# A change to a kernel

A Trainium2 kernel in raw Bass. Each change is traced through the code before it is run; then its result is given, and at the end why.

## The inputs

From the reference program:

~~~python
D_MODEL = 1024
BATCH = 1
SEQ = 1024
DEPTH = 1
N_HEADS = 8
HEAD_DIM = 64
ATTN_WIDTH = N_HEADS * HEAD_DIM
IDX_HEADS = 8
IDX_DIM = 64
INDEX_TOPK_MAX = 256
CONV_WIDTH = 512
CONV_GROUPS = 8
CONV_K = 3
N_BRANCHES = 2
D_FF = 2816
FFN_CONV_K = 3
Q_BLOCK = 64
EPS = 1e-6
kernel_name = "hybrid_gated_dsa_shortconv_convffn"
SPLIT_SIZES = (
    ATTN_WIDTH,
    ATTN_WIDTH,
    ATTN_WIDTH,
    IDX_HEADS * IDX_DIM,
    IDX_DIM,
    IDX_HEADS,
    CONV_WIDTH,
    CONV_WIDTH,
    CONV_WIDTH,
    N_BRANCHES * D_MODEL,
)
IN_COLS = sum(SPLIT_SIZES)
_drawn_inputs = setup_inputs
def setup_inputs(seed: int = 0) -> dict:
    key = jax.random.key(seed)
    ks = jax.random.split(key, 16)
    f32 = jnp.float32
    def nrm(k, shape, scale):
        return jax.random.normal(k, shape, f32) * scale
    return {
        "x": jax.random.normal(ks[0], (BATCH, SEQ, D_MODEL), f32),
        "norm_mix_g": 1.0 + nrm(ks[1], (DEPTH, D_MODEL), 0.02),
        "w_in": nrm(ks[2], (DEPTH, D_MODEL, IN_COLS), D_MODEL ** -0.5),
        "b_gate": nrm(ks[3], (DEPTH, N_BRANCHES * D_MODEL), 0.02),
        "w_attn_out": nrm(ks[4], (DEPTH, ATTN_WIDTH, D_MODEL), ATTN_WIDTH ** -0.5),
        "conv_w": nrm(ks[5], (DEPTH, CONV_K, CONV_WIDTH), CONV_K ** -0.5),
        "w_conv_out": nrm(ks[6], (DEPTH, CONV_WIDTH, D_MODEL), CONV_WIDTH ** -0.5),
        "w_o": nrm(ks[7], (DEPTH, D_MODEL, D_MODEL), D_MODEL ** -0.5),
        "norm_ffn_g": 1.0 + nrm(ks[8], (DEPTH, D_MODEL), 0.02),
        "w_up": nrm(ks[9], (DEPTH, D_MODEL, 2 * D_FF), D_MODEL ** -0.5),
        "ffn_conv_w": nrm(ks[10], (DEPTH, FFN_CONV_K, 2 * D_FF), FFN_CONV_K ** -0.5),
        "w_down": nrm(ks[11], (DEPTH, D_FF, D_MODEL), D_FF ** -0.5),
        "norm_final_g": 1.0 + nrm(ks[12], (D_MODEL,), 0.02),
    }
def setup_inputs(seed=0):
    import zlib
    import numpy as np
    out = dict(_drawn_inputs(seed))
    spreads = {}
    factors = {'b_gate': 8.0, 'norm_ffn_g': 4.434, 'norm_final_g': 2.894}
    for name, (base, spread) in spreads.items():
        noise = np.random.default_rng([zlib.crc32(name.encode()), seed]).standard_normal(out[name].shape)
        drawn = base * np.exp(spread * noise) if base else spread * noise
        out[name] = __import__('jax').numpy.asarray(drawn.astype(out[name].dtype))
    for name, factor in factors.items():
        out[name] = (out[name] * factor).astype(out[name].dtype)
    return out
~~~

## The kernel

This version passes the check below. Parts that the changes do not touch are left out, as marked.

~~~python
from contextlib import ExitStack, contextmanager
import numpy as np
import concourse.bass as bass
from concourse import mybir
P = 128
D = 1024
S = 1024
DT = D // P
ST = S // P
NH = 8
HD = 64
PT_ = NH * HD // P
# ... lines 13 to 18 left out
HALF = 512
# ... lines 20 to 23 left out
C_IKW = 0
C_IQ = 1
C_CONV = 5
# ... lines 27 to 31 left out
C_AO = 49
C_WO = 53
C_FF = 61
N_CHUNKS = 127
T_GMIX, T_GFFN, T_GFIN, T_BIAS = 0, 8, 16, 24
T_CONV = 40
T_FCONV = T_CONV + 3 * CT
N_CONST = T_FCONV + 3 * 2 * FT
# ... lines 40 to 42 left out
MASKED = -1e30
def mask_at(t):
    return P * t * (t + 1) // 2
def wide(w):
    return w // PT_ >= 4
def s_names(w):
    return [("s", w, 0), ("s", w, 1)] if wide(w) else [("s", w)]
# ... lines 50 to 56 stand in the diff
        order += [("gc", 2 * j), ("gc", 2 * j + 1), ("co", 2 * j), ("co", 2 * j + 1)]
    order += [("q", p) for p in range(PT_)] + [("k", p) for p in range(PT_)]
    order += [("v", 0)]
    for p in range(1, PT_):
        order += [("v", p), ("vt", p - 1)]
    order += [("ga", 0), ("vt", PT_ - 1)] + [("ga", e) for e in range(1, DT)]
    order += s_names(0) + s_names(1)
    for w in range(PAIRS + 1):
        t, p = divmod(w, PT_)
        a, b = (pt_names(w) if w < PAIRS else []), (s_names(w + 2) if w + 2 < PAIRS else [])
        order += a[:1] + b[:1] + a[1:] + b[1:]
        if w >= 1:
            order += [("o", w - 1)]
# ... lines 70 to 77 stand in the diff
    order += ["n2_sum", "n2_bc"]
    return {name: n for n, name in enumerate(order)}
def build(nc, xT, wts, consts, outT, bc_dram, ga_dram):
    f32, f32r = mybir.dt.float32, mybir.dt.float32r
# ... lines 82 to 84 left out
    scale = float(HD) ** -0.5
    iw_scale = float(NH) ** -0.5 * float(HD) ** -0.5
    KB = 1024
    base = 16512
    X = base
    Q = X + 64 * KB
    M = Q + 80 * KB
    W = M + 18 * KB
    G = W + 28 * KB
    Z = G + 8 * KB
    def at(name, shape, dt, where):
        return nc.alloc_sbuf_tensor_at(name, [P, *shape], dt, offset=where)
    w_raw = at("w_raw", [3, 8, P], f32, W)
    w_hi = at("w_hi", [2, 8, P], f32r, W + 12 * KB)
    w_lo = at("w_lo", [2, 8, P], f32r, W + 20 * KB)
    stage = at("stage", [2, S], f32, G)
    const = at("const", [N_CONST], f32, Z)
    ident = at("ident", [P], f32, Z + 1024)
    ones = at("ones", [P], f32, Z + 1536)
    small = at("small", [64], f32, Z + 2048)
    iw_tok = at("iw_tok", [ST, NH], f32, Z + 2304)
    negmax = at("negmax", [4], f32, Z + 2560)
# ... lines 107 to 123 stand in the diff
    cv_hi = at("cv_hi", [CT, S], f32r, Q + 48 * KB)
    cv_lo = at("cv_lo", [CT, S], f32r, Q + 64 * KB)
    q_raw = at("q_raw", [PT_, S], f32, Q)
    k_hi = at("k_hi", [PT_, S], f32r, Q + 16 * KB)
    k_lo = at("k_lo", [PT_, S], f32r, Q + 32 * KB)
# ... lines 129 to 136 left out
    pt_hi = at("pt_hi", [2, ST, 2, P], f32r, X + 32 * KB)
    pt_lo = at("pt_lo", [2, ST, 2, P], f32r, X + 48 * KB)
    at_hi = at("at_hi", [PT_, S], f32r, X + 32 * KB)
    at_lo = at("at_lo", [PT_, S], f32r, X + 48 * KB)
    gate_in = at("gate_in", [2, 2, S], f32, M)
# ... lines 142 to 152 stand in the diff
        def sem(name):
            return ctx.enter_context(nc.semaphore(name))
        const_in = sem("const_in")
        x_loaded = [sem(f"x_loaded{d}") for d in range(DT)]
        w_loaded = [sem(f"w_loaded{s}") for s in range(3)]
        w_hi_done, w_lo_done = sem("w_hi_done"), sem("w_lo_done")
        out_ready = sem("out_ready")
        evacuated = [sem(f"evacuated{i}") for i in range(4)]
# ... lines 161 to 168 stand in the diff
        topk_step, mask_done = sem("topk_step"), sem("mask_done")
        conv_step, conv_hi_done, conv_lo_done = sem("conv_step"), sem("conv_hi_done"), sem("conv_lo_done")
        gc_done, co_copied, bc_done = sem("gc_done"), sem("co_copied"), sem("bc_done")
        bc_stored = [sem("bc_stored0"), sem("bc_stored1")]
        ga_stored = [sem("ga_stored0"), sem("ga_stored1")]
        k_staged, k_lo_done, v_staged, v_lo_done = sem("k_staged"), sem("k_lo_done"), sem("v_staged"), sem("v_lo_done")
        qs_hi_done, qs_lo_done = sem("qs_hi_done"), sem("qs_lo_done")
        first_max_done = sem("first_max_done")
        exp_done, recip_done = sem("exp_done"), sem("recip_done")
        rc_widened, at_scaled = sem("rc_widened"), sem("at_scaled")
# ... lines 179 to 193 stand in the diff
            return evacuated[U[name] % 4]
        def logits_of(w, a):
            n = (w // PT_ + 1) * P
            return (("s", w, a), slice(0, n)) if wide(w) else (("s", w), slice(a * HALF, a * HALF + n))
# ... lines 198 to 217 left out
        def _(sp):
            def load_chunk(c, lap=None):
                if c >= 3:
                    sp.wait_ge(w_lo_done, c - 2 + (0 if lap is None else 12 * lap))
                src = wts[c] if lap is None else wts[ds(c + 12 * lap, 1)].rearrange("a p n -> p (a n)")
# ... lines 223 to 230 stand in the diff
                    for e in (2 * j, 2 * j + 1):
                        sp.wait_ge(bc_done, e + 1)
                        sp.dma_start(bc_dram[e], conv_c[:, 2 + e % 2]).then_inc(bc_stored[e % 2], 16)
                e = c - (C_GA + 5)
                if 0 <= e < DT:
                    wait_evacuated(sp, ("ga", e))
                    sp.dma_start(ga_dram[e], stage[:, e % 2]).then_inc(ga_stored[e % 2], 16)
            wait_evacuated(sp, s_names(PAIRS - 1)[-1])
            for n in range(2):
                sp.wait_ge(bc_stored[n], 16 * DT // 2)
                sp.wait_ge(ga_stored[n], 16 * DT // 2)
            for e in range(DT):
                if e >= 2:
                    sp.wait_ge(merged, e - 1)
                sp.dma_start(gate_in[:, e % 2, 0], ga_dram[e]).then_inc(gate_loaded[e % 2], 16)
                sp.dma_start(gate_in[:, e % 2, 1], bc_dram[e]).then_inc(gate_loaded[e % 2], 16)
                if e == 1:
                    sp.wait_ge(at_scaled, ST)
                    for d in range(DT):
                        sp.dma_start(h[:, d], xT[d]).then_inc(x_loaded[d], 16)
            for c in range(C_AO + 5, C_FF + 6):
                load_chunk(c)
            with sp.Fori(0, 5) as i:
# ... lines 254 to 261 stand in the diff
        def _(pe):
            def take_pair(name, more=0, laps=0):
                if U[name] >= 4:
                    pe.wait_ge(evacuated[U[name] % 4], U[name] // 4 + laps)
            def three(out, w_h, w_l, x_h, x_l, first, last):
                nc.tensor.matmul(out, w_h, x_h, start=first, stop=False)
                nc.tensor.matmul(out, w_h, x_l, start=False, stop=False)
                return nc.tensor.matmul(out, w_l, x_h, start=False, stop=last)
            def product(name, slot, blocks, x_h, x_l, each_k=None):
                for half in range(2):
                    cols = slice(half * HALF, (half + 1) * HALF)
                    for n, b in enumerate(blocks):
                        if each_k is not None and half == 0:
                            each_k(n)
                        last = three(psum(name)[:, cols], w_hi[:, slot, b], w_lo[:, slot, b],
                                     x_h(n)[:, cols], x_l(n)[:, cols], n == 0, n == len(blocks) - 1)
                last.then_inc(out_ready, 1)
            def chunk(c, names, x_h, x_l, each_k=None, lap=None, laps_psum=0):
                pe.wait_ge(w_lo_done, c + 1 + (0 if lap is None else 12 * lap))
                per = 8 // len(names)
# ... lines 282 to 312 stand in the diff
            last.then_inc(out_ready, 1)
            for s in ik_copied:
                pe.wait_ge(s, 16)
            for t in range(2, ST):
                for hh in range(NH):
# ... lines 318 to 324 stand in the diff
                        last = three(psum(name)[:, cols], iq_hi[r, p, q], iq_lo[r, p, q],
# ... lines 326 to 332 stand in the diff
                chunk(C_GROUP + 3 * j + 2, [("co", 2 * j), ("co", 2 * j + 1)],
                      lambda k: cv_hi[:, k], lambda k: cv_lo[:, k],
                      each_k=(lambda k: pe.wait_ge(conv_lo_done, k + 1)) if j == 0 else None)
            for p in range(PT_):
                chunk(C_Q + p, [("q", p)], *from_xn())
            for p in range(PT_):
                chunk(C_K + p, [("k", p)], *from_xn())
            def v_transposes(p):
                take_pair(("vt", p))
                wait_evacuated(pe, ("v", p))
                for t in range(ST):
                    last = nc.tensor.transpose(psum(("vt", p))[:, t * P:(t + 1) * P],
# ... lines 345 to 354 left out
            def logits(w, a):
# ... lines 356 to 362 left out
                for k0 in range(0, (t + 1) * P, HALF):
                    k1 = min(k0 + HALF, (t + 1) * P)
                    last = three(psum(name)[:, c.start + k0:c.start + k1],
# ... lines 366 to 369 left out
            def transpose_probs(w, a):
# ... lines 371 to 375 left out
                for kb in range(w // PT_ + 1):
                    last = nc.tensor.transpose(psum(name)[:, c0 + kb * P:c0 + (kb + 1) * P],
# ... lines 378 to 380 left out
            def probs_times_v(w):
# ... lines 382 to 385 left out
                for kb in range(t + 1):
                    last = three(psum(("o", w))[:, 0:2 * P], v_hi[:, kb, p * P:(p + 1) * P],
# ... lines 388 to 391 left out
            def reciprocals(t):
# ... lines 393 to 395 left out
                for p in range(PT_):
                    last = nc.tensor.transpose(psum(name)[:, p * P:(p + 1) * P], rc_wide[:, t % 2, p], ident[:])
# ... lines 398 to 418 left out
            for j in range(4):
                chunk(C_AO + j, [("ao", 2 * j), ("ao", 2 * j + 1)], lambda k: at_hi[:, k], lambda k: at_lo[:, k],
                      each_k=(lambda k: pe.wait_ge(at_lo_done, k + 1)) if j == 0 else None)
# ... lines 422 to 445 stand in the diff
            def split(c, lap=None):
                act.wait_ge(w_loaded[c % 3], 16 * (c // 3 + 1) + (0 if lap is None else 64 * lap))
# ... lines 448 to 483 stand in the diff
                    name, n = ("dots", t, hh), (t + 1) * P
                    wait_output(act, name)
                    if n_dots >= 2:
# ... lines 487 to 492 stand in the diff
            for n in range(3 * CT):
                p, which = divmod(n, 3)
                wait_output(act, ("conv", n))
                if n == 0:
                    act.wait_ge(score_step, n_dots)
                A.copy((conv_h, conv_c, conv_b)[which][:, p], psum(("conv", n))[:]).then_inc(freed(("conv", n)), 1)
# ... lines 499 to 536 left out
            def v_split(p):
                wait_output(act, ("vt", p))
                src = psum(("vt", p))[:].rearrange("p (t c) -> p t c", c=P)
# ... lines 540 to 583 left out
            def probs_hi(name):
                w, src, place = transposed(name)
# ... lines 586 to 589 left out
            def outputs(w):
# ... lines 591 to 593 left out
                cols = slice(t * P, (t + 1) * P)
# ... lines 595 to 621 left out
            for e in range(DT):
                act.wait_ge(merged, e + 1)
                A.copy(mg_hi[:, e], stage[:, e % 2]).then_inc(mg_hi_done, 1)
# ... lines 625 to 629 left out
                    act.wait_ge(mg_lo_done, DT)
            for d in range(DT):
                after_c = C_WO + d
# ... lines 633 to 646 stand in the diff
                groups = g + 2 * j
                for m in range(4):
                    if not first and m in (1, 3):
                        act.wait_ge(u_lo_done, 2 * groups - 1 + m // 2)
                    if not first and m in (0, 2):
# ... lines 652 to 669 stand in the diff
                for n in range(2):
                    g = 1 + n
                    ffn_group(g, C_FF + 4 + 6 * n, i=i)
                    ffn_hi(g, 1, g + 2 * i, i)
                    for k in range(2):
                        wait_output(act, ("dn", n, 4 * k + 3), 24 * i)
                        c = C_FF + 8 + 6 * n + k
# ... lines 677 to 686 stand in the diff
            def lo(c, lap=None):
                pool.wait_ge(w_hi_done, c + 1 + (0 if lap is None else 12 * lap))
                G_.tensor_tensor(w_lo[:, c % 2], w_raw[:, c % 3], w_hi[:, c % 2].bitcast(f32),
                                 ALU.subtract).then_inc(w_lo_done, 1)
            G_.memset(ident[:], 0.0).then_inc(ident_zero, 1)
            G_.memset(ones[:], 1.0).then_inc(fixed_ready, 1)
            G_.memset(mask[:, 0:mask_at(2)], 0.0).then_inc(ident_zero, 1)
# ... lines 694 to 696 left out
            for t in range(2):
                diag = mask[:, mask_at(t) + t * P:mask_at(t + 1)]
                last = G_.affine_select(out=diag, in_=diag, compare_op=ALU.is_ge, fill=MASKED, base=0,
                                        pattern=[[-1, P]], channel_multiplier=1)
# ... lines 701 to 706 stand in the diff
                G_.affine_select(out=diag, in_=diag, compare_op=ALU.is_ge, fill=ACAUSAL, base=0,
                                 pattern=[[-1, P]], channel_multiplier=1).then_inc(causal_done, 1)
            for c in range(C_CONV + 2, C_GROUP + 4):
                lo(c)
                if c in (C_CONV + 10, C_CONV + 13, C_GROUP + 2):
                    for p in {C_CONV + 10: (0,), C_CONV + 13: (1,), C_GROUP + 2: (2, 3)}[c]:
                        pool.wait_ge(conv_hi_done, p + 1)
                        G_.tensor_tensor(cv_lo[:, p], conv_b[:, p], cv_hi[:, p].bitcast(f32),
                                         ALU.subtract).then_inc(conv_lo_done, 1)
# ... lines 716 to 754 left out
            def scale_outputs(t):
# ... lines 756 to 759 left out
                G_.tensor_tensor(x, x, rc_tok[:, t % 2], ALU.mult).then_inc(at_scaled, 1)
# ... lines 761 to 763 left out
                    scale_outputs(t - 1)
            scale_outputs(ST - 1)
            for c in range(C_AO + 2, C_FF + 6):
# ... lines 767 to 773 stand in the diff
            with pool.Fori(0, 5) as i:
                for n in range(2):
                    g = 1 + n
                    for m in range(6):
                        lo(C_FF + 6 + 6 * n + m, i)
                        if m == 2:
# ... lines 780 to 785 stand in the diff
            steps = {}
            def step(s, ins):
                steps[s.name] = steps.get(s.name, 0) + 1
                ins.then_inc(s, 1)
                dve.wait_ge(s, steps[s.name])
            def accumulate(n, d):
                dve.wait_ge(square_done, DT * n + d + 1)
                if DT * n + d:
                    dve.wait_ge(acc_done, DT * n + d)
# ... lines 795 to 800 left out
            def norm_rms(n):
# ... lines 802 to 808 left out
                V.tensor_copy(t, v).then_inc(var_done, 1)
                dve.wait_ge(sqrt_done, n + 1)
# ... lines 811 to 813 left out
                step(newton, V.tensor_scalar(t, t, -0.5, 1.5, ALU.mult, ALU.add))
                step(newton, V.tensor_tensor(y, y, t, ALU.mult))
                if n == 0:
                    dve.wait_ge(fixed_ready, 3)
# ... lines 818 to 859 stand in the diff
                score = mask[:, mask_at(t):mask_at(t + 1)]
                n = (t + 1) * P
                for hh in range(NH):
# ... lines 863 to 871 left out
            def topk_rounds(t, rounds):
                score = mask[:, mask_at(t):mask_at(t + 1)]
                first = 2 * done_rounds[0]
# ... lines 875 to 918 left out
            def masked_max(w, a):
                t = w // PT_
                n = (t + 1) * P
                name, cols = logits_of(w, a)
# ... lines 923 to 933 left out
            def probs_lo(name):
                w, src, place = transposed(name)
# ... lines 936 to 962 left out
            for e in range(DT):
# ... lines 964 to 967 left out
                V.tensor_tensor(stage[:, e % 2], psum(("ao", e))[:], gate_in[:, e % 2, 0],
                                ALU.mult).then_inc(freed(("ao", e)), 1)
                wait_evacuated(dve, ("ao", e))
                V.tensor_tensor(stage[:, e % 2], stage[:, e % 2], gate_in[:, e % 2, 1], ALU.add).then_inc(merged, 1)
# ... lines 972 to 974 left out
            def add_to_h(name, e, more=0):
                wait_output(dve, name, more)
                V.tensor_tensor(h[:, e], psum(name)[:], h[:, e], ALU.add).then_inc(freed(name), 1)
            for e in range(DT):
# ... lines 979 to 1004 stand in the diff
                conv_taps(g, 0, groups, i)
                conv_taps(g, 1, groups, i)
                gate_times_value(g, 0, groups, i)
                conv_taps(g, 2, groups, i)
# ... lines 1009 to 1016 left out
            for e in range(DT):
                add_to_h(("dn", FT // 2 - 1, e), e)
                if e:
                    accumulate(2, e - 1)
# ... lines 1021 to 1033 stand in the diff
    ikw = np.zeros((D, P), w_in.dtype)
    ikw[:, 0:HD] = w_in[:, IK0:IK0 + HD]
    ikw[:, HD:HD + NH] = w_in[:, IW0:IW0 + NH]
    out = [cols(ikw, 0)]
# ... lines 1038 to 1049 left out
    def up(g):
        return [cols(w_up, c) for a in range(2) for c in ((2 * g + a) * P, FF + (2 * g + a) * P)]
# ... lines 1052 to 1084 left out
~~~

## The check

Each version is built for the chip and then run in the instruction-level simulator with its race detector on. The run must end, and the outputs must be finite and agree with the reference within bounds. A version can fail by a data race, a semaphore race, a deadlock, NaN or inf, wrong values, a read of memory that it has not written, or a refusal by the build. The simulator fills memory that was never written with NaN and refuses most reads of bytes that still belong to an earlier tile.

## Change 1, to the kernel above

~~~diff
--- before.py
+++ after.py
@@ -50,7 +50,7 @@
 def pt_names(w):
     return [("pt", w, 0), ("pt", w, 1)] if wide(w) else [("pt", w)]
 def tickets():
-    order = ["n0_sum", "n0_bc", "ikw", *[("iq", p) for p in range(PT_)], "iw_tok"]
+    order = ["ikw", ("iq", 0), "n0_sum", ("iq", 1), "n0_bc", ("iq", 2), ("iq", 3), "iw_tok"]
     order += [("dots", t, h) for t in range(2, ST) for h in range(NH)]
     order += [("conv", n) for n in range(3 * CT)]
     for j in range(4):
@@ -70,8 +70,7 @@
         if w >= 1 and p == 0:
             order += [("sums", t - 1)]
     order += [("ao", e) for e in range(DT)] + [("wo", e) for e in range(DT)]
-    order += ["n1_sum", "n1_bc"]
-    order += [("up", 0, m) for m in range(4)]
+    order += [("up", 0, 0), "n1_sum", ("up", 0, 1), "n1_bc", ("up", 0, 2), ("up", 0, 3)]
     for g in range(1, FT // 2):
         order += [("up", g, m) for m in range(4)] + [("dn", g - 1, e) for e in range(DT)]
     order += [("dn", FT // 2 - 1, e) for e in range(DT)]
@@ -107,17 +106,18 @@
     sums = at("sums", [2, NH], f32, Z + 2592)
     top8 = at("top8", [8], f32, Z + 2656)
     recips = at("recips", [2, NH], f32, Z + 2688)
+    nrm_acc = at("nrm_acc", [S], f32, Z + 3 * KB)
     xn_hi = at("xn_hi", [DT, S], f32r, X)
     xn_lo = at("xn_lo", [DT, S], f32r, X + 32 * KB)
     x_in = at("x_in", [DT, S], f32, Q)
-    nrm_acc = at("nrm_acc", [S], f32, Q + 64 * KB)
-    nrm_diag = at("nrm_diag", [ST, P], f32, Q + 68 * KB)
-    nrm_x = at("nrm_x", [2, S], f32, Q + 72 * KB)
-    iq_hi = at("iq_hi", [PT_, S], f32r, Q)
-    iq_lo = at("iq_lo", [PT_, S], f32r, Q + 16 * KB)
-    ik_hi = at("ik_hi", [S], f32r, Q + 32 * KB)
-    ik_lo = at("ik_lo", [S], f32r, Q + 36 * KB)
-    rel = at("rel", [2, S], f32, Q + 40 * KB)
+    nrm_diag = [at("nrm_diag0", [ST, P], f32, M + 2 * KB), at("nrm_diag1", [ST, P], f32, Q + 60 * KB)]
+    rrms = [at("rrms0", [S], f32, M + 6 * KB), at("rrms1", [S], f32, Q + 56 * KB)]
+    iq_raw = at("iq_raw", [2, S], f32, M + 10 * KB)
+    iq_hi = at("iq_hi", [PT_, S], f32r, Q + 32 * KB)
+    iq_lo = at("iq_lo", [PT_, S], f32r, Q + 48 * KB)
+    ik_hi = at("ik_hi", [S], f32r, Q + 64 * KB)
+    ik_lo = at("ik_lo", [S], f32r, Q + 68 * KB)
+    rel = at("rel", [2, S], f32, Q + 72 * KB)
     conv_h = at("conv_h", [CT, S], f32, Q)
     conv_c = at("conv_c", [CT, S], f32, Q + 16 * KB)
     conv_b = at("conv_b", [CT, S], f32, Q + 32 * KB)
@@ -142,11 +142,13 @@
     mg_hi = at("mg_hi", [DT, S], f32r, Q)
     mg_lo = at("mg_lo", [DT, S], f32r, Q + 32 * KB)
     h = at("h", [DT, S], f32, X)
-    xm_hi = at("xm_hi", [DT, S], f32r, Q)
-    xm_lo = at("xm_lo", [DT, S], f32r, Q + 32 * KB)
-    ff_t = at("ff_t", [4, S], f32, M)
-    u_hi = at("u_hi", [2, 2, S], f32r, X + 32 * KB)
-    u_lo = at("u_lo", [2, 2, S], f32r, X + 48 * KB)
+    xm_hi = at("xm_hi", [DT, S], f32r, X + 32 * KB)
+    xm_lo_parts = [at("xm_lo0", [4, S], f32r, Q + 64 * KB), at("xm_lo1", [4, S], f32r, M)]
+    up_out = at("up_out", [2, S], f32, Q)
+    ff_t = at("ff_t", [4, S], f32, Q + 8 * KB)
+    u_hi = at("u_hi", [2, 2, S], f32r, Q + 24 * KB)
+    u_lo = at("u_lo", [2, 2, S], f32r, Q + 40 * KB)
+    result = at("result", [DT, S], f32, Q)
     ctx = ExitStack()
     with ctx:
         pair = [ctx.enter_context(nc.psum_tensor(f"pair{i}", [P, S], f32)) for i in range(4)]
@@ -161,8 +163,10 @@
         fixed_ready, ident_zero = sem("fixed_ready"), sem("ident_zero")
         square_done, acc_done, newton = sem("square_done"), sem("acc_done"), sem("newton")
         var_done, sqrt_done, diag_done = sem("var_done"), sem("sqrt_done"), sem("diag_done")
-        scaled_done, norm_hi, norm_lo = sem("scaled_done"), sem("norm_hi"), sem("norm_lo")
-        ik_hi_done, iw_copied = sem("ik_hi_done"), sem("iw_copied")
+        gained_hi, gained_lo = sem("gained_hi"), sem("gained_lo")
+        x_scaled, xn_hi_done, xn_lo_done = sem("x_scaled"), sem("xn_hi_done"), sem("xn_lo_done")
+        idx_scaled, idx_lo_done = sem("idx_scaled"), sem("idx_lo_done")
+        ik_hi_done = sem("ik_hi_done")
         ik_copied = [sem("ik_hi_copied"), sem("ik_lo_copied")]
         iq_hi_done = sem("iq_hi_done")
         score_step, causal_done = sem("score_step"), sem("causal_done")
@@ -179,15 +183,20 @@
         pt_hi_done, at_hi_done, at_lo_done = sem("pt_hi_done"), sem("at_hi_done"), sem("at_lo_done")
         gate_loaded = [sem("gate_loaded0"), sem("gate_loaded1")]
         merged, mg_hi_done, mg_lo_done = sem("merged"), sem("mg_hi_done"), sem("mg_lo_done")
-        tap2_done, tap1_done = sem("tap2_done"), sem("tap1_done")
+        first_up_copied, first_up_scaled = sem("first_up_copied"), sem("first_up_scaled")
+        tap2_done, tap1_done, tap0_done = sem("tap2_done"), sem("tap1_done"), sem("tap0_done")
         silu_done, ff_done, u_hi_done, u_lo_done = sem("silu_done"), sem("ff_done"), sem("u_hi_done"), sem("u_lo_done")
-        out_scaled = sem("out_scaled")
+        result_gained = sem("result_gained")
+        result_scaled = {"dve": sem("result_scaled_dve"), "pool": sem("result_scaled_pool")}
         out_stored = [sem("out_stored0"), sem("out_stored1")]
         block = ctx.enter_context(nc.Block())
         def wait_output(eng, name, more=0):
             eng.wait_ge(out_ready, U[name] + 1 + more)
         def wait_evacuated(eng, name, laps=0):
             eng.wait_ge(evacuated[U[name] % 4], U[name] // 4 + 1 + laps)
+        def xm_lo(k):
+            return xm_lo_parts[k // 4][:, k % 4]
+        result_of = {"dve": [0, 1, 3, 4, 6, 7], "pool": [2, 5]}
         def psum(name):
             return pair[U[name] % 4]
         def freed(name):
@@ -223,8 +232,10 @@
                 sp.dma_start(w_raw[:, c % 3].rearrange("p a b -> p (a b)"), src).then_inc(w_loaded[c % 3], 16)
             sp.dma_start(const[:], consts).then_inc(const_in, 16)
             for d in range(DT):
+                if d < 2:
+                    load_chunk(d)
                 sp.dma_start(x_in[:, d], xT[d]).then_inc(x_loaded[d], 16)
-            for c in range(C_AO + 5):
+            for c in range(2, C_AO + 5):
                 load_chunk(c)
                 j, at_end = divmod(c - (C_GROUP + 2 + 5), 3)
                 if at_end == 0 and 0 <= j < 4:
@@ -254,8 +265,9 @@
                 for n in range(12):
                     load_chunk(C_FF + 6 + n, i)
             for d in range(DT):
-                sp.wait_ge(out_scaled, d + 1)
-                sp.dma_start(outT[d], nrm_x[:, d % 2]).then_inc(out_stored[d % 2], 16)
+                who = "dve" if d in result_of["dve"] else "pool"
+                sp.wait_ge(result_scaled[who], result_of[who].index(d) + 1)
+                sp.dma_start(outT[d], result[:, d]).then_inc(out_stored[d % 2], 16)
             for n in range(2):
                 sp.wait_ge(out_stored[n], 16 * DT // 2)
         @block.tensor
@@ -282,31 +294,45 @@
                 for n, name in enumerate(names):
                     take_pair(name, laps=laps_psum)
                     product(name, c % 2, range(n * per, (n + 1) * per), x_h, x_l, each_k)
-            def norm(n):
-                a, b = f"n{n}_sum", f"n{n}_bc"
-                take_pair(a)
+            def norm_sum(n):
+                name = f"n{n}_sum"
+                take_pair(name)
                 if n == 0:
                     pe.wait_ge(fixed_ready, 3)
                 pe.wait_ge(acc_done, DT * (n + 1))
                 for t in range(ST):
-                    last = nc.tensor.matmul(psum(a)[:, t:t + 1], nrm_acc[:, t * P:(t + 1) * P], ones[:, 0:1],
+                    last = nc.tensor.matmul(psum(name)[:, t:t + 1], nrm_acc[:, t * P:(t + 1) * P], ones[:, 0:1],
                                             start=True, stop=True)
                 last.then_inc(out_ready, 1)
-                take_pair(b)
+            def norm_spread(n):
+                name = f"n{n}_bc"
+                take_pair(name)
                 pe.wait_ge(diag_done, n + 1)
                 for half in range(2):
-                    last = nc.tensor.matmul(psum(b)[:, half * HALF:(half + 1) * HALF], ones[:],
-                                            nrm_diag[:, 4 * half:4 * half + 4].rearrange("p a b -> p (a b)"),
+                    last = nc.tensor.matmul(psum(name)[:, half * HALF:(half + 1) * HALF], ones[:],
+                                            nrm_diag[min(n, 1)][:, 4 * half:4 * half + 4].rearrange("p a b -> p (a b)"),
                                             start=True, stop=True)
                 last.then_inc(out_ready, 1)
             def from_xn():
                 return (lambda k: xn_hi[:, k]), (lambda k: xn_lo[:, k])
-            norm(0)
-            chunk(C_IKW, ["ikw"], *from_xn(), each_k=lambda k: pe.wait_ge(norm_lo, k + 1))
-            for p in range(PT_):
+            for k in range(DT):
+                pe.wait_ge(gained_lo, k + 1)
+                for n, name in enumerate(("ikw", ("iq", 0))):
+                    if k == 0:
+                        pe.wait_ge(w_lo_done, n + 1)
+                    for half in range(2):
+                        cols = slice(half * HALF, (half + 1) * HALF)
+                        last = three(psum(name)[:, cols], w_hi[:, n, k], w_lo[:, n, k],
+                                     xn_hi[:, k, cols], xn_lo[:, k, cols], k == 0, k == DT - 1)
+                    if k == DT - 1:
+                        last.then_inc(out_ready, 1)
+            norm_sum(0)
+            chunk(C_IQ + 1, [("iq", 1)], *from_xn())
+            norm_spread(0)
+            for p in range(2, PT_):
                 chunk(C_IQ + p, [("iq", p)], *from_xn())
             take_pair("iw_tok")
-            pe.wait_ge(iw_copied, 1)
+            pe.wait_ge(idx_scaled, 1)
             for t in range(ST):
                 last = nc.tensor.transpose(psum("iw_tok")[:, t * NH:(t + 1) * NH],
                                            stage[HD:HD + NH, 0, t * P:(t + 1) * P], ident[HD:HD + NH, HD:HD + NH])
@@ -318,7 +344,7 @@
                     name = ("dots", t, hh)
                     p, r = hh // 2, slice(HD * (hh % 2), HD * (hh % 2) + HD)
                     take_pair(name)
-                    wait_evacuated(pe, ("iq", p))
+                    pe.wait_ge(idx_lo_done, p + 2)
                     for k0 in range(0, (t + 1) * P, HALF):
                         cols = slice(k0, min(k0 + HALF, (t + 1) * P))
                         q = slice(t * P, (t + 1) * P)
@@ -326,7 +352,8 @@
                                      ik_hi[r, cols], ik_lo[r, cols], True, True)
                     last.then_inc(out_ready, 1)
             for n in range(3 * CT):
-                chunk(C_CONV + n, [("conv", n)], *from_xn())
+                chunk(C_CONV + n, [("conv", n)], *from_xn(),
+                      each_k=(lambda k: pe.wait_ge(xn_lo_done, k + 1)) if n == 0 else None)
             for j in range(4):
                 chunk(C_GROUP + 3 * j, [("gc", 2 * j)], *from_xn())
                 chunk(C_GROUP + 3 * j + 1, [("gc", 2 * j + 1)], *from_xn())
@@ -422,24 +449,29 @@
             for e in range(DT):
                 chunk(C_WO + e, [("wo", e)], lambda k: mg_hi[:, k], lambda k: mg_lo[:, k],
                       each_k=(lambda k: pe.wait_ge(mg_lo_done, k + 1)) if e == 0 else None)
-            norm(1)
-            def up(g, c, more=None, laps=0):
-                for m in range(4):
-                    chunk(c + m, [("up", g, m)], lambda k: xm_hi[:, k], lambda k: xm_lo[:, k],
-                          each_k=(lambda k: pe.wait_ge(norm_lo, DT + k + 1)) if g == 0 and m == 0 else None,
-                          lap=more, laps_psum=laps)
+            def up(g, m, c, more=None, laps=0):
+                chunk(c + m, [("up", g, m)], lambda k: xm_hi[:, k], xm_lo,
+                      each_k=(lambda k: pe.wait_ge(gained_lo, DT + k + 1)) if g == 0 and m == 0 else None,
+                      lap=more, laps_psum=laps)
             def down(g, c, more=None, laps=0):
                 pe.wait_ge(u_lo_done, 2 * g + 2 + (0 if more is None else 4 * more))
                 for n in range(2):
                     chunk(c + n, [("dn", g, 4 * n + e) for e in range(4)],
-                          lambda k: u_hi[:, g % 2, k], lambda k: u_lo[:, g % 2, k], lap=more, laps_psum=laps)
-            up(0, C_FF)
+                          lambda k: u_hi[:, (g + 1) % 2, k], lambda k: u_lo[:, (g + 1) % 2, k], lap=more, laps_psum=laps)
+            up(0, 0, C_FF)
+            norm_sum(1)
+            up(0, 1, C_FF)
+            norm_spread(1)
+            up(0, 2, C_FF)
+            up(0, 3, C_FF)
             with pe.Fori(0, 5) as i:
                 for n in range(2):
-                    up(1 + n, C_FF + 4 + 6 * n, i, 6 * i)
+                    for m in range(4):
+                        up(1 + n, m, C_FF + 4 + 6 * n, i, 6 * i)
                     down(n, C_FF + 8 + 6 * n, i, 6 * i)
             down(FT // 2 - 1, N_CHUNKS - 2)
-            norm(2)
+            norm_sum(2)
+            norm_spread(2)
         @block.scalar
         def _(act):
             A = nc.scalar
@@ -448,36 +480,52 @@
                 if c >= 2:
                     wait_output(act, last_of[c - 2], 0 if lap is None else 24 * lap)
                 A.copy(w_hi[:, c % 2], w_raw[:, c % 3]).then_inc(w_hi_done, 1)
-            def norm(n, src, arrived):
-                for d in range(DT):
-                    arrived(d)
-                    if DT * n + d >= 2:
-                        act.wait_ge(acc_done, DT * n + d - 1)
-                    A.activation(stage[:, d % 2], src[:, d], ACT.Square).then_inc(square_done, 1)
+            def square(n, d, src):
+                if DT * n + d >= 2:
+                    act.wait_ge(acc_done, DT * n + d - 1)
+                A.activation(stage[:, d % 2], src[:, d], ACT.Square).then_inc(square_done, 1)
+            def gained(d, src, g0, hi):
+                A.activation(hi[:, d], src[:, d], ACT.Copy, scale=const[:, g0 + d:g0 + d + 1]).then_inc(gained_hi, 1)
+            def sqrt(n):
                 act.wait_ge(var_done, n + 1)
                 A.activation(small[:, 8:16], small[:, 0:8], ACT.Sqrt).then_inc(sqrt_done, 1)
-            def norm_split(n, hi):
-                for d in range(DT):
-                    act.wait_ge(scaled_done, DT * n + d + 1)
-                    A.copy(hi[:, d], nrm_x[:, d % 2]).then_inc(norm_hi, 1)
+            def spread(n):
+                wait_output(act, f"n{n}_bc")
+                A.copy(rrms[min(n, 1)][:], psum(f"n{n}_bc")[:]).then_inc(freed(f"n{n}_bc"), 1)
             def after(c):
                 split(c + 2)
-            norm(0, x_in, lambda d: act.wait_ge(x_loaded[d], 16))
             split(0)
-            split(1)
-            norm_split(0, xn_hi)
+            act.wait_ge(const_in, 16)
+            for d in range(DT):
+                act.wait_ge(x_loaded[d], 16)
+                gained(d, x_in, T_GMIX, xn_hi)
+                square(0, d, x_in)
+                if d == 0:
+                    split(1)
             wait_output(act, "ikw")
-            A.copy(ik_hi[0:HD], psum("ikw")[0:HD]).then_inc(ik_hi_done, 1)
-            A.mul(stage[HD:HD + NH, 0], psum("ikw")[HD:HD + NH], iw_scale).then_inc(iw_copied, 1)
+            act.wait_ge(acc_done, DT)
+            A.copy(stage[0:HD + NH, 0], psum("ikw")[0:HD + NH]).then_inc(freed("ikw"), 1)
             after(C_IKW)
+            wait_output(act, ("iq", 0))
+            A.copy(stage[:, 1], psum(("iq", 0))[:]).then_inc(freed(("iq", 0)), 1)
+            after(C_IQ)
+            sqrt(0)
+            spread(0)
+            after(C_IQ + 1)
+            act.wait_ge(idx_scaled, 1)
+            A.copy(ik_hi[0:HD], stage[0:HD, 0]).then_inc(ik_hi_done, 1)
+            act.wait_ge(idx_scaled, 2)
+            A.copy(iq_hi[:, 0], stage[:, 1]).then_inc(iq_hi_done, 1)
             act.wait_ge(ik_hi_done, 1)
             act.dma_start(ik_hi[HD:P].bitcast(f32), ik_hi[0:HD].bitcast(f32)).then_inc(ik_copied[0], 16)
-            wait_evacuated(act, "ikw")
+            act.wait_ge(idx_lo_done, 1)
             act.dma_start(ik_lo[HD:P].bitcast(f32), ik_lo[0:HD].bitcast(f32)).then_inc(ik_copied[1], 16)
-            for p in range(PT_):
-                wait_output(act, ("iq", p))
-                A.copy(iq_hi[:, p], psum(("iq", p))[:]).then_inc(iq_hi_done, 1)
-                after(C_IQ + p)
+            for p in range(1, PT_):
+                if p >= 2:
+                    wait_output(act, ("iq", p))
+                    after(C_IQ + p)
+                wait_evacuated(act, ("iq", p))
+                A.copy(iq_hi[:, p], iq_raw[:, p % 2]).then_inc(iq_hi_done, 1)
             n_dots = 0
             for t in range(2, ST):
                 for hh in range(NH):
@@ -487,6 +535,10 @@
                         act.wait_ge(score_step, n_dots - 1)
                     A.activation(rel[:, n_dots % 2, 0:n], psum(name)[:, 0:n], ACT.Relu).then_inc(freed(name), 1)
                     n_dots += 1
+                    if n_dots % 4 == 0 and n_dots <= 4 * DT:
+                        d = n_dots // 4 - 1
+                        act.wait_ge(x_scaled, d + 1)
+                        A.copy(xn_hi[:, d], x_in[:, d]).then_inc(xn_hi_done, 1)
             def conv_hi(p):
                 act.wait_ge(conv_step, 5 * (p + 1))
                 A.copy(cv_hi[:, p], conv_b[:, p]).then_inc(conv_hi_done, 1)
@@ -633,14 +685,14 @@
                 wait_output(act, ("wo", d))
                 split(after_c + 2)
                 h_ready(d)
-                act.wait_ge(acc_done, DT + d - 1)
-                A.activation(stage[:, d % 2], h[:, d], ACT.Square).then_inc(square_done, 1)
-            act.wait_ge(var_done, 2)
-            A.activation(small[:, 8:16], small[:, 0:8], ACT.Sqrt).then_inc(sqrt_done, 1)
-            norm_split(1, xm_hi)
-            def tap2(g, m, col, more=0, laps=0, wait_slot=True):
-                wait_output(act, ("up", g, m), more)
-                A.activation(ff_t[:, m], psum(("up", g, m))[:], ACT.Copy, scale=const[:, col]).then_inc(tap2_done, 1)
+                gained(d, h, T_GFFN, xm_hi)
+                square(1, d, h)
+            def tap2(g, m, col, laps=0):
+                if g == 0 and m == 0:
+                    act.wait_ge(first_up_scaled, 1)
+                else:
+                    wait_evacuated(act, ("up", g, m), laps)
+                A.activation(ff_t[:, m], up_out[:, m % 2], ACT.Copy, scale=const[:, col]).then_inc(tap2_done, 1)
             def ffn_group(g, c, first=False, i=None):
                 j = 0 if i is None else i
                 lap = i
@@ -652,18 +704,27 @@
                         act.wait_ge(silu_done, 2 * groups - 1 + m // 2)
                     col = T_FCONV + 12 * g + 3 * m + 2
                     col = slice(col, col + 1) if i is None else ds(col + 24 * i, 1)
-                    tap2(g, m, col, 24 * j)
-                    split(c + m + 2, lap)
+                    wait_output(act, ("up", g, m), 24 * j)
+                    if first and m == 0:
+                        A.copy(up_out[:, 0], psum(("up", 0, 0))[:]).then_inc(freed(("up", 0, 0)), 1)
+                        split(c + 2)
+                        sqrt(1)
+                        wait_output(act, ("up", 0, 1))
+                        split(c + 3)
+                        spread(1)
+                    elif not (first and m == 1):
+                        split(c + m + 2, lap)
+                    tap2(g, m, col, 6 * j)
                     if m in (1, 3):
                         if not first:
                             act.wait_ge(ff_done, 2 * groups - 1 + m // 2)
-                        wait_evacuated(act, ("up", g, m - 1), 6 * j)
+                        act.wait_ge(tap0_done, 4 * groups + m)
                         A.activation(stage[:, m // 2], ff_t[:, m - 1], ACT.Silu).then_inc(silu_done, 1)
                     if m == 2:
                         ffn_hi(g, 0, groups, j)
             def ffn_hi(g, a, groups, j):
                 act.wait_ge(ff_done, 2 * groups + a + 1)
-                A.copy(u_hi[:, g % 2, a], ff_t[:, 2 * a + 1]).then_inc(u_hi_done, 1)
+                A.copy(u_hi[:, (g + 1) % 2, a], ff_t[:, 2 * a + 1]).then_inc(u_hi_done, 1)
             ffn_group(0, C_FF, first=True)
             ffn_hi(0, 1, 0, 0)
             with act.Fori(0, 5) as i:
@@ -677,10 +738,11 @@
                         split(c + 2, i)
             for d in range(DT):
                 wait_evacuated(act, ("dn", FT // 2 - 1, d))
-                act.wait_ge(acc_done, 2 * DT + d - 1)
-                A.activation(stage[:, d % 2], h[:, d], ACT.Square).then_inc(square_done, 1)
-            act.wait_ge(var_done, 3)
-            A.activation(small[:, 8:16], small[:, 0:8], ACT.Sqrt).then_inc(sqrt_done, 1)
+                square(2, d, h)
+                A.activation(result[:, d], h[:, d], ACT.Copy,
+                             scale=const[:, T_GFIN + d:T_GFIN + d + 1]).then_inc(result_gained, 1)
+            sqrt(2)
+            spread(2)
         @block.gpsimd
         def _(pool):
             G_ = nc.gpsimd
@@ -701,6 +763,10 @@
             last.then_inc(fixed_ready, 1)
             for c in range(C_CONV + 2):
                 lo(c)
+            for d in range(DT):
+                pool.wait_ge(xn_hi_done, d + 1)
+                G_.tensor_tensor(xn_lo[:, d], x_in[:, d], xn_hi[:, d].bitcast(f32),
+                                 ALU.subtract).then_inc(xn_lo_done, 1)
             for t in range(2, ST):
                 pool.wait_ge(score_step, NH * (t - 1))
                 diag = mask[:, mask_at(t) + t * P:mask_at(t + 1)]
@@ -767,7 +833,7 @@
                 lo(c)
             def u_lo_part(g, a, n):
                 pool.wait_ge(u_hi_done, n)
-                G_.tensor_tensor(u_lo[:, g % 2, a], ff_t[:, 2 * a + 1], u_hi[:, g % 2, a].bitcast(f32),
+                G_.tensor_tensor(u_lo[:, (g + 1) % 2, a], ff_t[:, 2 * a + 1], u_hi[:, (g + 1) % 2, a].bitcast(f32),
                                  ALU.subtract).then_inc(u_lo_done, 1)
             u_lo_part(0, 0, 1)
             u_lo_part(0, 1, 2)
@@ -780,6 +846,10 @@
                             u_lo_part(g, 0, 4 * i + 2 * g + 1)
                         if m == 3:
                             u_lo_part(g, 1, 4 * i + 2 * g + 2)
+            for n, d in enumerate(result_of["pool"]):
+                pool.wait_ge(result_gained, d + 1)
+                wait_evacuated(pool, "n2_bc")
+                G_.tensor_tensor(result[:, d], result[:, d], rrms[1][:], ALU.mult).then_inc(result_scaled["pool"], 1)
         @block.vector
         def _(dve):
             V = nc.vector
@@ -818,42 +888,56 @@
                 else:
                     wait_output(dve, f"n{n - 1}_bc")
                 for t in range(ST):
-                    last = V.tensor_scalar(nrm_diag[:, t], ident[:], y[:, t:t + 1], None, ALU.mult)
+                    last = V.tensor_scalar(nrm_diag[min(n, 1)][:, t], ident[:], y[:, t:t + 1], None, ALU.mult)
                 last.then_inc(diag_done, 1)
-            def norm_scale(n, src, g0, hi, lo_):
-                b = f"n{n}_bc"
-                wait_output(dve, b)
-                def low(d):
-                    dve.wait_ge(norm_hi, DT * n + d + 1)
-                    V.tensor_tensor(lo_[:, d], nrm_x[:, d % 2], hi[:, d].bitcast(f32),
-                                    ALU.subtract).then_inc(norm_lo, 1)
-                for d in range(DT):
-                    if DT * n + d >= 2:
-                        dve.wait_ge(norm_lo, DT * n + d - 1)
-                    V.scalar_tensor_tensor(nrm_x[:, d % 2], src[:, d], const[:, g0 + d:g0 + d + 1],
-                                           psum(b)[:], ALU.mult, ALU.mult).then_inc(scaled_done, 1)
-                    if d:
-                        low(d - 1)
-                low(DT - 1)
-                if n:
-                    wait_evacuated(dve, f"n{n - 1}_bc")
-                V.tensor_copy(small[:, 32:33], psum(b)[:, 0:1]).then_inc(freed(b), 1)
+            def gained_low(n, d, src, g0, lo_part, hi):
+                dve.wait_ge(gained_hi, DT * n + d + 1)
+                V.scalar_tensor_tensor(lo_part, src[:, d], const[:, g0 + d:g0 + d + 1], hi[:, d].bitcast(f32),
+                                       ALU.mult, ALU.subtract).then_inc(gained_lo, 1)
             dve.wait_ge(const_in, 16)
             for d in range(DT):
+                gained_low(0, d, x_in, T_GMIX, xn_lo[:, d], xn_hi)
                 accumulate(0, d)
             norm_rms(0)
-            norm_scale(0, x_in, T_GMIX, xn_hi, xn_lo)
+            wait_evacuated(dve, "n0_bc")
+            wait_evacuated(dve, "ikw")
+            x = stage[0:HD + NH, 0]
+            V.tensor_tensor(x, x, rrms[0][0:HD + NH], ALU.mult).then_inc(idx_scaled, 1)
+            wait_evacuated(dve, ("iq", 0))
+            V.tensor_tensor(stage[:, 1], stage[:, 1], rrms[0][:], ALU.mult).then_inc(idx_scaled, 1)
+            def scale_iq(p):
+                wait_output(dve, ("iq", p))
+                if p == 3:
+                    dve.wait_ge(idx_lo_done, 3)
+                V.tensor_tensor(iq_raw[:, p % 2], psum(("iq", p))[:], rrms[0][:], ALU.mult).then_inc(freed(("iq", p)), 1)
+            def iq_low(p):
+                dve.wait_ge(iq_hi_done, p + 1)
+                if p:
+                    wait_evacuated(dve, ("iq", p))
+                else:
+                    dve.wait_ge(idx_scaled, 2)
+                V.tensor_tensor(iq_lo[:, p], iq_raw[:, p % 2] if p else stage[:, 1], iq_hi[:, p].bitcast(f32),
+                                ALU.subtract).then_inc(idx_lo_done, 1)
+            def scale_x(d):
+                V.scalar_tensor_tensor(x_in[:, d], x_in[:, d], const[:, T_GMIX + d:T_GMIX + d + 1], rrms[0][:],
+                                       ALU.mult, ALU.mult).then_inc(x_scaled, 1)
+            scale_iq(1)
             dve.wait_ge(ik_hi_done, 1)
-            wait_output(dve, "ikw")
-            dve.wait_ge(iw_copied, 1)
-            V.tensor_tensor(ik_lo[0:HD], psum("ikw")[0:HD], ik_hi[0:HD].bitcast(f32),
-                            ALU.subtract).then_inc(freed("ikw"), 1)
-            for p in range(PT_):
-                dve.wait_ge(iq_hi_done, p + 1)
-                V.tensor_tensor(iq_lo[:, p], psum(("iq", p))[:], iq_hi[:, p].bitcast(f32),
-                                ALU.subtract).then_inc(freed(("iq", p)), 1)
+            V.tensor_tensor(ik_lo[0:HD], stage[0:HD, 0], ik_hi[0:HD].bitcast(f32),
+                            ALU.subtract).then_inc(idx_lo_done, 1)
+            dve.wait_ge(gained_lo, DT)
+            iq_low(0)
+            iq_low(1)
+            for d in range(4):
+                scale_x(d)
+            for p in (2, 3):
+                scale_iq(p)
+                iq_low(p)
+                for d in (2 * p, 2 * p + 1):
+                    scale_x(d)
             wait_output(dve, "iw_tok")
-            V.tensor_copy(iw_tok[:].rearrange("p t h -> p (t h)"), psum("iw_tok")[:, 0:ST * NH]).then_inc(freed("iw_tok"), 1)
+            V.tensor_scalar(iw_tok[:].rearrange("p t h -> p (t h)"), psum("iw_tok")[:, 0:ST * NH], iw_scale, None,
+                            ALU.mult).then_inc(freed("iw_tok"), 1)
             wait_evacuated(dve, "iw_tok")
             n_dots = 0
             for t in range(2, ST):
@@ -979,26 +1063,34 @@
                 dve.wait_ge(x_loaded[e], 32)
                 add_to_h(("wo", e), e)
                 if e:
+                    gained_low(1, e - 1, h, T_GFFN, xm_lo(e - 1), xm_hi)
                     accumulate(1, e - 1)
+            gained_low(1, DT - 1, h, T_GFFN, xm_lo(DT - 1), xm_hi)
             accumulate(1, DT - 1)
             norm_rms(1)
-            norm_scale(1, h, T_GFFN, xm_hi, xm_lo)
+            wait_evacuated(dve, "n1_bc")
+            wait_evacuated(dve, ("up", 0, 0))
+            V.tensor_tensor(up_out[:, 0], up_out[:, 0], rrms[1][:], ALU.mult).then_inc(first_up_scaled, 1)
             def conv_taps(g, m, groups, i=None):
                 j = 0 if i is None else i
                 base_col = T_FCONV + 12 * g + 3 * m
                 def tap(k):
                     return const[:, base_col + k:base_col + k + 1] if i is None else const[:, ds(base_col + k + 24 * i, 1)]
-                t, src = ff_t[:, m], psum(("up", g, m))
+                t, src = ff_t[:, m], up_out[:, m % 2]
+                if i is not None or g or m:
+                    wait_output(dve, ("up", g, m), 24 * j)
+                    if i is not None or g or m >= 2:
+                        dve.wait_ge(tap0_done, 4 * groups + m - 1)
+                    V.tensor_tensor(src, psum(("up", g, m))[:], rrms[1][:], ALU.mult).then_inc(freed(("up", g, m)), 1)
                 dve.wait_ge(tap2_done, 4 * groups + m + 1)
                 V.scalar_tensor_tensor(t[:, 1:S], src[:, 0:S - 1], tap(1), t[:, 1:S], ALU.mult,
                                        ALU.add).then_inc(tap1_done, 1)
                 dve.wait_ge(tap1_done, 4 * groups + m + 1)
                 V.scalar_tensor_tensor(t[:, 2:S], src[:, 0:S - 2], tap(0), t[:, 2:S], ALU.mult,
-                                       ALU.add).then_inc(freed(("up", g, m)), 1)
+                                       ALU.add).then_inc(tap0_done, 1)
             def gate_times_value(g, a, groups, i=None):
-                j = 0 if i is None else i
                 dve.wait_ge(silu_done, 2 * groups + a + 1)
-                wait_evacuated(dve, ("up", g, 2 * a + 1), 6 * j)
+                dve.wait_ge(tap0_done, 4 * groups + 2 * a + 2)
                 V.tensor_tensor(ff_t[:, 2 * a + 1], ff_t[:, 2 * a + 1], stage[:, a], ALU.mult).then_inc(ff_done, 1)
             def ffn_group(g, i=None):
                 groups = g if i is None else g + 2 * i
@@ -1021,13 +1113,10 @@
             accumulate(2, DT - 1)
             norm_rms(2)
             wait_output(dve, "n2_bc")
-            for d in range(DT):
-                if d >= 2:
-                    dve.wait_ge(out_stored[d % 2], 16 * (d // 2))
-                elif d == 0:
-                    dve.wait_ge(norm_lo, 2 * DT)
-                V.scalar_tensor_tensor(nrm_x[:, d % 2], h[:, d], const[:, T_GFIN + d:T_GFIN + d + 1],
-                                       psum("n2_bc")[:], ALU.mult, ALU.mult).then_inc(out_scaled, 1)
+            for d in result_of["dve"]:
+                dve.wait_ge(result_gained, d + 1)
+                V.tensor_tensor(result[:, d], result[:, d], psum("n2_bc")[:],
+                                ALU.mult).then_inc(result_scaled["dve"], 1)
 def pack(w_in, w_attn_out, w_conv_out, w_o, w_up, w_down):
     def cols(w, c0):
         return w[:, c0:c0 + P].reshape(-1, P, P).transpose(1, 0, 2)
~~~

### Trace

1. Hunks in order.
- `tickets()`: the first eight names become ikw 0, iq0 1, n0_sum 2, iq1 3, n0_bc 4, iq2 5, iq3 6, iw_tok 7. n1_sum and n1_bc move between the up(0,m). The totals are unchanged.
- Buffers: `nrm_acc` moves to Z. `nrm_diag`, `rrms`, `iq_raw`, `iq_*`, `ik_*`, `rel`, `xm_*`, `up_out`, `ff_t`, `u_*` and `result` move or are new.
- Semaphores and helpers: gained_*, x_scaled, idx_*, tap0_done and result_* are new.
- SP: chunks 0 and 1 load among the x tiles. Stores come from `result`.
- PE: ikw and iq0 are interleaved over k. Norm sum and spread are split. Each `up` is called per m.
- ACT: gain and split come before the norm. `rrms` is spread from PSUM. `xn_hi` is rewritten during the dots.
- Pool: xn_lo is rebuilt. Two result tiles are scaled there.
- DVE: gained_low, index scaling, scale_x, up scaling, and the final multiply.

2. Space. Z lies at base + 64+80+18+28+8 = 198 KiB. `nrm_acc` ends at Z+7 KiB, which is 16512 + 205·1024 = 226432 bytes, against 229376 in the partition. `const` holds 184 floats, or 736 bytes, and `recips` ends at Z+2752. It fits.

3. Start of PE. Tickets 0 to 3 need no release. At k=0 PE waits `w_lo_done` 1 and 2, and ACT runs `split(0)`, then `split(1)` after d=0. Slots n=0,1 equal c%2. The groups lie in pairs 0 and 1, each half in its own bank, so neither `start` clears the other's bits. At k=7 the increments arrive in ticket order. n0_sum uses pair 2. iq1 (chunk 2) needs `split(2)`, issued after the ikw copy. n0_bc waits evacuated[0]≥1 from that copy. iq2 waits evacuated[1]≥1, from ACT's iq0 copy.

4. Does ACT block a weight that PE needs? `split(3)` precedes `sqrt(0)`, and `sqrt(0)` needs only n0_sum. `spread(0)` needs n0_bc, whose diagonal follows the sqrt. `split(4)` needs iq1, already issued by PE before the spread. iq3 (chunk 4) follows. No cycle.

5. `stage`. Squares use both halves; the copies into it follow `act.wait_ge(acc_done, DT)`. DVE scales it after n0_bc and iq0 are evacuated. ACT reads it after idx_scaled 1 and 2. DVE's own reread for ik_lo follows `ik_hi_done`, and for iq_low(0) follows `dve.wait_ge(idx_scaled, 2)`. PE's iw transpose waits idx_scaled 1. Closed.

6. idx_lo_done counts ik 1, iq0 2, iq1 3, iq2 4, iq3 5. PE's `p + 2` gives 2 to 5. `scale_iq(3)` reuses iq_raw[1] after count 3, with ACT's read covered by iq_hi_done 2. Those counts agree.

7. Can the xn rewrite overtake iq reads? ACT copies at n_dots 4, 8, …, 32 for d=0..7, after an output of dots. PE completes matmuls in order, so every iq matmul is finished. x_in was scaled after all gained_low and accumulate steps. Pool subtracts after xn_hi_done, and conv 0 waits xn_lo_done 1 to 8 in its first half. conv_h overwrites x_in only after conv 0's output, hence after all Pool reads.

8. Could Pool's new loop deadlock with the causal masks? Pool now waits for 32 dots before the first `affine_select` that raises `causal_done`. The dots need ACT and DVE scoring. `topk_rounds` is defined after the scoring loop, so topk work through that function follows it. The scoring body is partly left out; no printed line there waits on causal_done. lo(5) and lo(6) precede the new loop, and lo(7) is needed only after conv 0. No printed cycle.

9. M. The initial mask ends at 128·3·4 = 1536 bytes. nrm_diag0 begins at 2048, rrms0 at 6 KiB, iq_raw at 10 KiB and ends at 18 KiB. If the mask fills M, its later scores overwrite these, but DVE writes them after its own last use, after iq_hi_done 4, and after PE finished the spread. The line placing `mask` is left out.

10. FFN placement in Q: up_out 0–8, ff_t 8–24, u_hi 24–40, u_lo 40–56, rrms1 56–60, diag1 60–64, xm_lo0 64–80 KiB. mg_hi and mg_lo occupied 0–64; diag1 is written after wo 7 completed. xm_hi at X+32 KiB replaces at_*, read in ao before wo. xm_lo1 over gate_in is DVE after DVE's last merge, whose loads had landed.

11. First FFN group. ACT copies up00 and frees it, splits c+2, runs sqrt, waits up01, splits c+3, then spreads. PE runs up00, n1_sum, up01, n1_bc in that order; diag_done needs the sqrt already issued. up02 takes up00's pair. tap2(0,0) waits first_up_scaled; tap2(0,1) waits DVE's release of up01. No cycle.

12. up_out reuse. Group g, m waits tap0_done ≥ 4g+m−1. For g=1, m=0 this is 3, the finish of (0,2); for m=1 it is 4. At lap 4 (i=4, n=1, groups=10) m=0 waits 39, the finish of group 9's m=2. ACT's read is covered by the earlier tap2_done wait. The silu at m=1 waits 4g+1, and at m=3 waits 4g+3, the right even tiles.

13. u parity. Group 0 writes index 1, and `down(0)` reads (0+1)%2 = 1. Loop g=1 writes 0 and down(1) reads 0. Group 10 writes index 1 at Q+32–40 KiB, and `result` ends at Q+32 KiB, so dn(10,·) may still read while ACT writes result 0 to 7. ff_t reads by Pool ended, since down waits u_lo_done 22.

14. End. Final tickets are absolute. Pool waits result_gained d+1 and n2_bc's evacuation before reading rrms1; SP waits each engine's own semaphore, with indices in `result_of` order: d=2 waits Pool 1, d=5 Pool 2, d=7 DVE 6. Pool touches SBUF only.

15. Is n2_bc read by two engines at once? ACT runs `A.copy(rrms..., psum("n2_bc"))`, and DVE runs `V.tensor_tensor(... psum("n2_bc")[:] ...)`; both wait only on out_ready, and nothing orders them. Neither changes the data, so values cannot race. The Trainium skill's page on PSUM counts reads against reads on one bank and quadrant as a collision on hardware. Whether the check flags two reads is not settled by the check's wording, "two accesses … that nothing orders, a PSUM bank conflict among them". This stays open.

16. Values. rrms depends on the token, the free dimension, so scaling after the projection is equivalent, and it is applied before the conv taps, which mix tokens. iw gets `iw_scale` in the token copy.

17. Weighing. Waits, memory lifetimes and ring counts close in the printed lines. The riskiest write, `result` over u_hi, is closed by `(g + 1) % 2`. The one open point is the pair of reads of n2_bc, possibly counted as B. With no writer in that pair, a pass is the likelier forecast.

Verdict before the run: it passes the check (chance of passing: 64 in 100).

### Result

The version failed with a data race.

~~~text
PsumBankConflict: PSUM bank conflict (core 0): DVE READ(pair3) and the earlier Activation READ(pair3) both use PSUM bank 6, partitions 0-31, and nothing orders them: the earlier instruction is Activation instruction #603 and engine DVE is only synchronized with Activation instructions through #602.
Prior Instruction I-7618 : ACT TensorCopy wait:S[out_ready]>=396 out=[dt.float32@rrms1_69_set:[[1024, 128], [1, 1024]]] in=[dt.float32@pair3_set:[[1024, 128], [1, 1024]]]  update:S[evacuated3]++1
Current Instruction I-9979 : DVE TensorTensor wait:S[result_gained]>=1 out=[dt.float32@result_107_set:[[8192, 128], [1, 1024]]] in=[dt.float32@result_107_set:[[8192, 128], [1, 1024]], dt.float32@pair3_set:[[1024, 128], [1, 1024]]] op=AluOpType.mult  update:S[result_scaled_dve]++1
~~~

## Why change 1 failed

Another version passed the same check. Against the failing version:

~~~diff
--- before.py
+++ after.py
@@ -1112,10 +1112,10 @@
                     accumulate(2, e - 1)
             accumulate(2, DT - 1)
             norm_rms(2)
-            wait_output(dve, "n2_bc")
+            wait_evacuated(dve, "n2_bc")
             for d in result_of["dve"]:
                 dve.wait_ge(result_gained, d + 1)
-                V.tensor_tensor(result[:, d], result[:, d], psum("n2_bc")[:],
+                V.tensor_tensor(result[:, d], result[:, d], rrms[1][:],
                                 ALU.mult).then_inc(result_scaled["dve"], 1)
 def pack(w_in, w_attn_out, w_conv_out, w_o, w_up, w_down):
     def cols(w, c0):
~~~

The rule is on the Trainium skill's PSUM page and is enforced by the checker: two engines may not use one PSUM bank and 32-partition quadrant unordered, reads against reads included.

In change 1, `spread(2)` makes ACT read the pair: `A.copy(rrms[min(n, 1)][:], psum(f"n{n}_bc")[:])`, with n = 2. It waits for `out_ready` 396. DVE passes `wait_output(dve, "n2_bc")`, the same event, then `result_gained` 1, and reads `psum("n2_bc")[:]` in its first multiply.

`result_gained` is incremented before `sqrt(2)` and `spread(2)`. The latest ACT instruction DVE knows of is therefore probably the sqrt, seen through `dve.wait_ge(sqrt_done, n + 1)`, which fits "through #602". The copy is #603. The message names both reads, bank 6 and partitions 0-31.

Before the change DVE alone read "n2_bc"; ACT had no such copy. In change 1, at norms 0 and 1, DVE waits for evacuation and reads `rrms`.

The repair changes the wait to `wait_evacuated(dve, "n2_bc")` and the operand to `rrms[1][:]`. This orders DVE after the copy and takes DVE off the bank, so it cures the fault.

On a chip the result would be at risk when the reads overlap: the same page measures ScalarE-read with VectorE-read raising `PSUM_COLLISION`, with wrong data for colliding readers. This kernel was not run on a chip here.

The trace in hindsight. Step 15 found the right pair but did not count it as a fault. It said "Neither changes the data, so values cannot race", directly before citing the page that counts read against read as a collision. That page also says colliding readers mostly get wrong data, so the claim was false.

It then left open whether two reads are flagged, although the wording it quotes for the check, accesses "that nothing orders, a PSUM bank conflict among them", does not require a writer; that wording is not in the check as printed above.

The step also said both engines "wait only on out_ready". DVE waits on `result_gained` as well; that does not help, because ACT increments it before `spread(2)`.

Step 17 assumed that having no writer made a pass likelier, and its "Waits, memory lifetimes and ring counts close" passed over this missing wait. The neighbouring Pool line, `wait_evacuated(pool, "n2_bc")`, showed the ordering that DVE lacked. Step 14 read that line and did not compare it.

To carry over. When a change adds a second engine's read of a PSUM pair, as ACT's copy to `rrms` does here, check that a semaphore orders it against every other engine's read of the same bank and quadrant; two reads collide too.
